# Two-layer transformer: causal attention, memory cross-attention and convolved gated feed-forward

A Trainium2 kernel in raw Bass, and a series of changes to it. Each change is traced through the code, then its result is given.

The kernel runs two layers, each with a mix, a mem and an ffn sublayer, and streams its large weight matrices through a ring of four slabs. The sync engine loads a slab into `raw`, ScalarE makes `w_hi` and VectorE makes `w_lo`, and TensorE multiplies it into `acc`, which has two parities of two half-sequence banks. The semaphores `raw_landed`, `hi_ready`, `lo_ready` and `slab_used` order that ring. ScalarE and VectorE also evacuate PSUM and run the softmax steps, and VectorE forms the outputs `yg`, while GpSimd turns sums of squares in `stats` into reciprocal roots. All order between engines comes from counted semaphores; `LV` and `SV` shift the thresholds of the per-layer ones by the entries of `PER_LAYER`.

## The inputs

The reference program's inputs, by name, type and shape:

~~~text
x: float32 [1, 256, 2048]
mem: float32 [1, 256, 2048]
positions: int32 [1, 256]
w_in_ab: float32 [1, 2048, 6144]
w_out_ab: float32 [1, 2048, 2048]
w_in_c: float32 [1, 2048, 6160]
b_f: float32 [1, 16]
w_out_c: float32 [1, 2048, 2048]
g_mix_pre: float32 [2, 2048]
g_mix_post: float32 [2, 2048]
g_mem_kv: float32 [2, 2048]
g_mem_pre: float32 [2, 2048]
g_mem_post: float32 [2, 2048]
w_mq: float32 [2, 2048, 512]
w_mk: float32 [2, 2048, 512]
w_mv: float32 [2, 2048, 512]
w_mo: float32 [2, 512, 2048]
g_ffn_pre: float32 [2, 2048]
g_ffn_post: float32 [2, 2048]
w_up: float32 [2, 2048, 11264]
conv_w: float32 [2, 3, 11264]
conv_b: float32 [2, 11264]
w_down: float32 [2, 5632, 2048]
~~~

## The kernel

This version passes the check below. Parts that the changes do not touch are left out, as marked.

~~~python
from contextlib import ExitStack
import numpy as np
import concourse.bass as bass
from concourse import mybir
F32 = mybir.dt.float32
F32R = mybir.dt.float32r
I32 = mybir.dt.int32
ALU = mybir.AluOpType
ACT = mybir.ActivationFunctionType
AX = mybir.AxisListType
P = 128
D = 2048
SEQ = 256
HALF = 2
KT = D // P
HEADS = D // P
LAYERS = 2
MEM_HEADS = 4
MEM_KT = MEM_HEADS * P // P
D_FF = 5632
FF_KT = D_FF // P
N = 512
SLAB_KT = 2
RING = 4
AHEAD = 2
TAIL = 4
LEAD = 3
GS = KT // SLAB_KT
FF_GS = FF_KT // SLAB_KT
MEM_GS = MEM_KT // SLAB_KT
D_GROUPS = D // N
FF_GROUPS = D_FF // N
FF_TILES = 2 * FF_KT
CW = 3
EPS = 1e-6
SCALE = float(P) ** -0.5
MASKED = -1.0e30
GAINS = ("mix_pre", "mem_kv", "mem_pre", "ffn_pre")
ROT = P // 4
ROT_HALF = ROT // 2
# ... lines 41 to 48 left out
PHASE, LAYER_SLABS = layer_slabs()
TOTAL_SLABS = LAYERS * LAYER_SLABS
def build(nc, x, mem, positions, w_in_ab, w_out_ab, w_in_c, b_f, w_out_c,
# ... lines 52 to 56 left out
    with ctx:
        ARENA = 212 * 1024 - 4288
        arena = ctx.enter_context(nc.sbuf_tensor("arena", [P, ARENA // 4], F32))
# ... lines 60 to 85 left out
        KB = 1024
# ... lines 87 to 130 left out
        acc = ctx.enter_context(nc.psum_tensor("acc", [P, 2, HALF, N], F32))
        tp = ctx.enter_context(nc.psum_tensor("tp", [P, 2, N], F32))
        aux = ctx.enter_context(nc.psum_tensor("aux", [P, 2, N], F32))
        made = {}
        def sem(name):
            if name not in made:
                made[name] = ctx.enter_context(nc.semaphore(name))
            return made[name]
# ... lines 139 to 144 left out
        out_stored = sem("out_stored")
        PER_LAYER = dict(
            xT=11, a_hi=22, a_lo=22, x_sq=8, xc=4, rstd=1, y_half=4, y_sq=8, yc=6, y_rstd=2, yg_done=8,
            g_landed_0=32, g_landed_1=32, x_new=16,
            qk_t=8, qk_ev_a=8, qk_ev_d=8, qk_st_a=8, qk_st_d=8, v_ev_a=4, v_ev_d=4,
            tables_landed=96, conv_t=1, conv_st=1, s=16, s_max=32, row_max=16, exp=32, recip=16, p=32, p_t=16,
            p_st=16, o_t=16, o_hi=16, o_lo=16,
            mem_landed=64, mem_t=8, m_hi=16, m_lo=16, mem_sq=8, mc=4, m_rstd=1, m_ev_a=3, m_ev_d=3, mqk_t=2,
            mqk_st_a=2, mqk_st_d=2, ms=4, ms_max=4, m_max=4, m_exp=8, m_recip=4, mp=8, mp_t=4, mp_st=4, mo_t=4,
            mo_hi=4, mo_lo=4,
            u_t=22, u_ev_a=22, u_ev_d=22, tap_a=88, conv_done=176, silu=11, prod=11, hid_hi=11, hid_lo=11)
        def LS(layer, name):
            return sem(name)
        def LV(layer, name, value):
            return sem(name), value + layer * PER_LAYER.get(name, 0)
        def stat(row, a, b):
            return stats[:, row, a:b]
        NORM_STEPS = KT // SLAB_KT
        ITEMS = NORM_STEPS + LEAD
        def item(i):
            return (i % LEAD, (i // LEAD,)) if i < 2 * LEAD else (i - LEAD, (0, 1))
# ... lines 166 to 179 left out
        SUBS = []
        for L in range(LAYERS):
            SUBS += [("mix", L), ("mem", L), ("ffn", L)]
        PRE = {"mix": 0, "mem": 2, "ffn": 3}
        POST = {"mix": g_mix_post, "mem": g_mem_post, "ffn": g_ffn_post}
# ... lines 185 to 187 left out
        def S(sub, name):
            return sem(f"{sub[0]}_{name}")
        def SV(sub, name, value):
            before = 0 if (name, sub[0]) == ("x_new", "mix") else PER_LAYER.get(name, 0)
            return sem(f"{sub[0]}_{name}"), value + sub[1] * before
        def gain(sub, kt):
            return gT[:, PRE[sub[0]], sub[1], kt:kt + 1]
        def pair_heads(q):
            return (2 * q, 2 * q + 1) if 0 <= q < HEADS // 2 else ()
        def m_out(h):
            return acc[:, 0, h, 0:SEQ] if h < 2 else tp[:, h - 2, 0:SEQ]
        block = ctx.enter_context(nc.Block())
        @block.sync
        def _(sp):
            def slab(n, s, src):
                if not (isinstance(n, int) and n < RING):
                    sp.wait_ge(lo_ready, n - (RING - 1))
                sp.dma_start(raw[:, s], src.rearrange("(j p) n -> p j n", p=P)).then_inc(raw_landed[s], 16)
            def groups(n0, w, cols, slabs):
                for g, c0 in enumerate(cols):
# ... lines 208 to 222 left out
            for L in range(LAYERS):
# ... lines 224 to 236 left out
                if L:
                    sp.wait_ge(slab_used, n0)
                small = LS(L, "tables_landed")
                sp.dma_start(masks[:, 0, :], causal_mask).then_inc(small, 16)
# ... lines 241 to 282 left out
        def _(act):
            def split(n, s):
                act.wait_ge(raw_landed[s], landed(n, s))
                if not (isinstance(n, int) and n < RING):
                    act.wait_ge(slab_used, n - (RING - 1))
                act.activation(w_hi[:, s], raw[:, s], ACT.Copy).then_inc(hi_ready, 1)
            def landed(n, s):
                if isinstance(n, int):
                    return 16 * (n // RING + 1)
                return (n - s) * (16 // RING) + 16
            def ahead(n, s=None):
                if isinstance(n, int) and n + AHEAD >= TOTAL_SLABS:
                    return
                split(n + AHEAD, (n + AHEAD) % RING if s is None else (s + AHEAD) % RING)
            def norm_hi(sub, i):
                act.wait_ge(*SV(sub, "xT", i + 1))
                for j in range(SLAB_KT):
                    bank, kt, cols = item_tile(i, j)
                    act.activation(a_hi[:, kt, cols], bank, ACT.Copy, scale=gain(sub, kt)).then_inc(S(sub, "a_hi"), 1)
            squared = {"last": None}
            def square(src, h, c, at, scratch, done):
                row, k = at
                if squared["last"]:
                    act.wait_ge(squared["last"], squared[squared["last"].name])
                act.activation(scratch[:], src, ACT.Square, scale=float(D) ** -0.5,
                               accum_out=stats[:, row, k + 2 * c + h:k + 2 * c + h + 1]).then_inc(done, 1)
                squared["last"] = done
                squared[done.name] = squared.get(done.name, 0) + 1
            def x_squares(sub, c):
                for h in range(HALF):
                    square(x_sb[:, h, c * N:(c + 1) * N], h, c, (0, 0), junk, S(sub, "x_sq"))
            def gain_chunk(sub, g):
                if g >= 2:
                    act.wait_ge(*SV(sub, "yg_done", y_count(sub, g - 2, 1)))
                elif prev_sub(sub):
                    act.wait_ge(*SV(prev_sub(sub), "yg_done", y_count(prev_sub(sub), 2 + g, 1)))
                row = POST[sub[0]][sub[1]:sub[1] + 1, g * N:(g + 1) * N]
                act.dma_start(g_post[:, g % 2, :], row.to_broadcast([P, N]))\
                    .then_inc(S(sub, f"g_landed_{g % 2}"), 16)
            def start(sub, n):
                split(n + 2, (n + 2) % RING)
                norm_hi(sub, 2)
                split(n + 3, (n + 3) % RING)
                for i in range(LEAD, 2 * LEAD + 1):
                    norm_hi(sub, i)
                for s in range(2, GS):
                    split(n + s + 2, (n + s + 2) % RING)
                    if 2 * LEAD + s - 1 < ITEMS:
                        norm_hi(sub, 2 * LEAD + s - 1)
                    if 2 <= s < 2 + D_GROUPS:
                        x_squares(sub, s - 2)
                    if s in (GS - 2, GS - 1):
                        gain_chunk(sub, s - (GS - 2))
            def y_square(sub, g, h, n_done):
                if n_done is None:
                    act.wait_ge(*SV(sub, "y_half", TAIL if g == D_GROUPS - 1 else TAIL - MEM_GS))
                else:
                    act.wait_ge(slab_used, n_done)
                over = sub[0] == "ffn" and (g, h) != (D_GROUPS - 1, 1)
                square(acc[:, g % 2, h, :], h, g, (3, 0), junk_ffn if over else junk, S(sub, "y_sq"))
            def tail(sub, after, e):
                ahead(e - 4)
                ahead(e - 3)
                if sub[0] == "mem":
                    y_square(sub, 2, 0, None)
                y_square(sub, 3, 0, None)
                ahead(e - 2)
                if sub[0] == "mem":
                    y_square(sub, 2, 1, e - MEM_GS)
                if after:
                    norm_hi(after, 0)
                ahead(e - 1)
                if after:
                    norm_hi(after, 1)
                y_square(sub, 3, 1, e)
            split(0, 0)
            split(1, 1)
            for L in range(LAYERS):
# ... lines 361 to 368 left out
                def qk_evac(G, par):
                    act.wait_ge(slab_used, G * GS + (n0 + PHASE["qkv"] + GS))
                    act.wait_ge(*SV(mix, "rstd", 1))
                    if not (isinstance(G, int) and G < 2):
                        act.wait_ge(*LV(L, "qk_t", G - 1))
                    act.activation(qk_stage[:, par, 0, :], acc[:, par, 0, :], ACT.Copy,
                                   scale=stat(1, 0, 1)).then_inc(LS(L, "qk_ev_a"), 1)
                def qk_store(G):
                    act.wait_ge(*LV(L, "qk_t", G + 1))
# ... lines 378 to 387 left out
                if L == 0:
                    act.wait_ge(sem("angles"), 1)
                    act.activation(sin_t[:], ang[:, 4], ACT.Sin).then_inc(sem("tables"), 1)
                    act.activation(cos_t[:], ang[:, 5], ACT.Sin, bias=half_pi[:], scale=-1.0).then_inc(sem("tables"), 1)
                qk_group(1, 1, n + GS)
                with act.Fori(1, 4) as i:
                    for k in range(2):
                        qk_group(i * 2 + k, k, i * (2 * GS) + (n + k * GS))
                def v_evac(vg):
                    act.wait_ge(slab_used, n0 + PHASE["qkv"] + (9 + vg) * GS)
                    act.activation(v_sb[:, 0, vg * N:(vg + 1) * N], acc[:, vg % 2, 0, :], ACT.Copy,
                                   scale=stat(1, 0, 1)).then_inc(LS(L, "v_ev_a"), 1)
                def load_mem(c):
                    act.dma_start(mem_in[:], mem[0, :, c * N:(c + 1) * N].rearrange("(h p) n -> p h n", p=P))\
                        .then_inc(LS(L, "mem_landed"), 16)
                def mem_step(q):
# ... lines 404 to 408 left out
                    if r in (1, 2):
                        m = 2 * c + r - 1
                        act.wait_ge(*LV(L, "mem_t", m + 1))
                        for j in range(SLAB_KT):
                            kt = SLAB_KT * m + j
                            act.activation(m_hi[:, kt, :], tp[:, m % 2, j * SEQ:(j + 1) * SEQ], ACT.Copy,
                                           scale=gT[:, 1, L, kt:kt + 1]).then_inc(LS(L, "m_hi"), 1)
                    if r == 2:
                        for h in range(HALF):
# ... lines 418 to 421 left out
                for vg in range(4):
                    for s in range(GS):
# ... lines 424 to 430 left out
                        if L and vg == 1 and s == 2:
                            act.wait_ge(*LV(L, "tables_landed", 16 * 8))
                            act.activation(wf_hi[:], wf_raw[:], ACT.Copy).then_inc(LS(L, "wf_hi"), 1)
                        if L and vg == 2 and s == 4:
                            act.wait_ge(*LV(L, "fg", 3))
                            act.activation(fabs[:], fabs[:], ACT.Exp, scale=-1.0).then_inc(LS(L, "fe"), 1)
                            act.wait_ge(*LV(L, "fe", 1))
                            act.activation(fabs[:], fabs[:], ACT.Ln, bias=1.0).then_inc(LS(L, "fe"), 1)
                        mem_step((vg - 1) * GS + s)
                        ahead(n + (8 + vg) * GS + s)
                def o_hi(h):
                    act.wait_ge(*LV(L, "o_t", h + 1))
                    act.activation(a_hi[:, h, :], acc[:, 1, h % 2, 0:SEQ], ACT.Copy).then_inc(LS(L, "o_hi"), 1)
                def probs(h):
                    act.wait_ge(*LV(L, "row_max", h + 1))
                    o = 8 * (h % 4)
                    for t, (a, b) in enumerate(((0, W0), (W0, W0 + W1))):
                        act.activation(prob[:, h % 4, a:b], prob[:, h % 4, a:b], ACT.Exp,
                                       bias=stats[:, 2, o + 2 + t:o + 3 + t],
                                       accum_out=stats[:, 2, o + 4 + t:o + 5 + t]).then_inc(LS(L, "exp"), 1)
                def prob_store(h):
                    act.wait_ge(*LV(L, "p_t", h + 1))
                    if h >= 2:
                        act.wait_ge(*LV(L, "o_t", h - 1))
                    act.activation(probT[:, h % 2, :], aux[:, h % 2, 0:W0 + W1], ACT.Copy).then_inc(LS(L, "p_st"), 1)
                def attend_first(q):
                    for h in pair_heads(q - 2):
                        o_hi(h)
                    for h in pair_heads(q):
                        probs(h)
                def attend_last(q):
                    for h in pair_heads(q - 1):
                        prob_store(h)
                n = n0 + PHASE["mk"]
                for s in range(GS):
                    if s == 0:
                        v_evac(3)
                    attend_first(s)
                    ahead(n + s)
                    attend_last(s)
                def y_group(sub, g, s, slabs, n):
                    if g and s == 0:
                        for h in range(HALF):
                            y_square(sub, g - 1, h, n + g * slabs)
                    if 1 <= g < D_GROUPS - 1 and s == 1:
                        gain_chunk(sub, g + 1)
                def m_evac(n_done, par, dst, scale, done):
                    act.wait_ge(slab_used, n_done)
                    act.activation(dst[:, 0, :], acc[:, par, 0, :], ACT.Copy, scale=scale).then_inc(done, 1)
                def m_store(k, dst):
                    act.wait_ge(*LV(L, "mqk_t", k + 1))
                    act.activation(dst[:, 0:2, :], aux[:, 0, :].rearrange("p (a b) -> p a b", a=2), ACT.Copy)\
                        .then_inc(LS(L, "mqk_st_a"), 1)
                n = n0 + PHASE["out"]
                for g in range(D_GROUPS):
                    for s in range(GS):
                        y_group(mix, g, s, GS, n)
                        if g * GS + s >= D_GROUPS * GS - TAIL:
                            continue
                        if g == 0:
                            if s == 0:
                                act.wait_ge(*LV(L, "m_rstd", 1))
                                m_evac(n, 0, mk_stage, stat(1, 2, 3), LS(L, "m_ev_a"))
                            if s == 0:
                                attend_last(GS)
                            attend_first(GS + s)
                            if s == 4:
                                m_store(0, mkT)
                        ahead(n + g * GS + s)
                n = n0 + PHASE["mq"]
                tail(mix, mm, n)
                start(mm, n)
                def m_probs(h):
                    act.wait_ge(*LV(L, "m_max", h + 1))
                    for t in range(HALF):
                        act.activation(mprob[:, h, t * SEQ:(t + 1) * SEQ], tp[:, h % 2, t * SEQ:(t + 1) * SEQ],
                                       ACT.Exp, scale=SCALE, bias=stats[:, 2, 8 * h + 2 + t:8 * h + 3 + t],
                                       accum_out=stats[:, 2, 8 * h + 4 + t:8 * h + 5 + t])\
                            .then_inc(LS(L, "m_exp"), 1)
                def m_prob_store(h):
                    act.wait_ge(*LV(L, "mp_t", h + 1))
                    act.activation(mprobT[:, h, :], aux[:, h % 2, :], ACT.Copy).then_inc(LS(L, "mp_st"), 1)
                n = n0 + PHASE["mv"]
                for s in range(GS):
                    if s == 0:
                        act.wait_ge(*SV(mm, "rstd", 1))
                        m_evac(n, 0, mq_stage, stat(1, 0, 1), LS(L, "m_ev_a"))
                    if s == 1:
                        m_store(1, mqT)
                    if s >= 4:
                        m_prob_store(s - 4)
                    if 2 <= s < 2 + MEM_HEADS:
                        m_probs(s - 2)
                    ahead(n + s)
                m_evac(n + GS, 1, mv_sb, stat(1, 2, 3), LS(L, "m_ev_a"))
                for h in range(MEM_HEADS):
                    act.wait_ge(*LV(L, "mo_t", h + 1))
                    act.activation(a_hi[:, h, :], m_out(h), ACT.Copy).then_inc(LS(L, "mo_hi"), 1)
                n = n0 + PHASE["mo"]
                for g in range(2):
                    for s in range(MEM_GS):
                        y_group(mm, g, s, MEM_GS, n)
                        if g * MEM_GS + s < D_GROUPS * MEM_GS - TAIL:
                            ahead(n + g * MEM_GS + s)
                        if (g, s) == (1, 1):
                            for h in range(HALF):
                                y_square(mm, 1, h, n + 2 * MEM_GS)
                            gain_chunk(mm, 3)
                n = n0 + PHASE["up"]
                tail(mm, ffn, n)
                start(ffn, n)
                def u_evac(k, G, dst, par):
                    act.wait_ge(slab_used, G * GS + (n0 + PHASE["up"] + GS))
                    if not (isinstance(G, int) and G < 2):
                        act.wait_ge(*LV(L, "u_t", G - 1))
                    act.activation(dst[:, 0, :], acc[:, par, 0, :], ACT.Copy, scale=stat(1, 0, 1))\
                        .then_inc(LS(L, "u_ev_a"), 1)
                def conv_tap(G, src, dst, par, i):
# ... lines 549 to 551 left out
                    for j in range(4):
                        c = i * 4 + (j + par * FF_KT)
                        act.activation(dst[:, j, :], src[:, j // 2, (j % 2) * SEQ:(j % 2 + 1) * SEQ], ACT.Identity,
                                       scale=tap(CW - 1, c), bias=tap(CW, c)).then_inc(LS(L, "tap_a"), 1)
                def tap(t, c):
                    return convT[:, t, bass.ds(c, 1)]
# ... lines 558 to 560 left out
                def hid_hi_part(i):
                    act.wait_ge(*LV(L, "prod", i + 1))
                    act.activation(hid_hi[:, bass.ds(i * 4, 4), :], conv_val[:], ACT.Copy).then_inc(LS(L, "hid_hi"), 1)
                def val_tail(i, q):
                    if q == 0:
# ... lines 566 to 596 left out
        def _(dve):
            def split(n, s):
                dve.wait_ge(hi_ready, n + 1)
                dve.tensor_tensor(w_lo[:, s], raw[:, s], w_hi[:, s].bitcast(F32), ALU.subtract).then_inc(lo_ready, 1)
            def ahead(n, s=None):
                if isinstance(n, int) and n + AHEAD >= TOTAL_SLABS:
                    return
                split(n + AHEAD, (n + AHEAD) % RING if s is None else (s + AHEAD) % RING)
# ... lines 605 to 615 left out
            def norm_lo(sub, i):
                dve.wait_ge(*SV(sub, "a_hi", SLAB_KT * (i + 1)))
                for j in range(SLAB_KT):
                    bank, kt, cols = item_tile(i, j)
                    dve.scalar_tensor_tensor(out=a_lo[:, kt, cols], in0=bank, scalar=gain(sub, kt),
                                             in1=a_hi[:, kt, cols].bitcast(F32),
                                             op0=ALU.mult, op1=ALU.subtract).then_inc(S(sub, "a_lo"), 1)
            def y_gain(sub, g, h):
                dve.wait_ge(*SV(sub, f"g_landed_{g % 2}", 16 * (g // 2 + 1)))
                dve.wait_ge(*SV(sub, "y_sq", y_count(sub, g, h)))
                dve.tensor_tensor(yg[:, h, g * N:(g + 1) * N], acc[:, g % 2, h, :], g_post[:, g % 2, :], ALU.mult)\
                    .then_inc(S(sub, "yg_done"), 1)
            def start(sub, n):
                norm_add(sub, 3)
                norm_add(sub, 4)
                split(n + 2, (n + 2) % RING)
                norm_lo(sub, 2)
                norm_add(sub, 5)
                norm_lo(sub, 3)
                norm_add(sub, 6)
                norm_lo(sub, 4)
                split(n + 3, (n + 3) % RING)
                norm_lo(sub, 5)
                norm_add(sub, 7)
                norm_lo(sub, 6)
                for s in range(2, GS):
                    if 2 * LEAD + s < ITEMS:
                        norm_add(sub, 2 * LEAD + s)
                    split(n + s + 2, (n + s + 2) % RING)
                    if 2 * LEAD + s - 1 < ITEMS:
                        norm_lo(sub, 2 * LEAD + s - 1)
            def tail(sub, after, e):
                ahead(e - 4)
                ahead(e - 3)
                if sub[0] == "mem":
                    y_gain(sub, 2, 0)
                y_gain(sub, 3, 0)
                if after:
                    for i in range(LEAD):
                        norm_add(after, i)
                ahead(e - 2)
                if sub[0] == "mem":
                    y_gain(sub, 2, 1)
                if after:
                    norm_lo(after, 0)
                ahead(e - 1)
                if after:
                    norm_lo(after, 1)
                y_gain(sub, 3, 1)
            dve.memset(minus_half[:], -0.5).then_inc(sem("consts"), 1)
            dve.memset(half_pi[:], float(np.pi / 2)).then_inc(sem("consts"), 1)
            dve.wait_ge(sem("gain_t"), 1)
            dve.tensor_copy(gT[:].rearrange("p a l k -> p (a l k)"), aux[:, 0, 0:P]).then_inc(sem("gain_st"), 1)
            split(0, 0)
            split(1, 1)
            for L in range(LAYERS):
# ... lines 672 to 706 left out
                def qk_evac(G, par):
                    dve.wait_ge(slab_used, G * GS + (n0 + PHASE["qkv"] + GS))
                    dve.wait_ge(*SV(mix, "rstd", 1))
                    if not (isinstance(G, int) and G < 2):
# ... lines 711 to 743 left out
                def v_evac(vg):
                    dve.wait_ge(slab_used, n0 + PHASE["qkv"] + (9 + vg) * GS)
                    dve.tensor_scalar(v_sb[:, 1, vg * N:(vg + 1) * N], acc[:, vg % 2, 1, :], stat(1, 1, 2), None,
                                      ALU.mult).then_inc(LS(L, "v_ev_d"), 1)
                def mem_step(q):
                    if 0 <= q < 4 * D_GROUPS and q % 4 in (1, 2):
                        m = 2 * (q // 4) + q % 4 - 1
                        dve.wait_ge(*LV(L, "m_hi", SLAB_KT * (m + 1)))
                        for j in range(SLAB_KT):
                            kt = SLAB_KT * m + j
                            dve.scalar_tensor_tensor(out=m_lo[:, kt, :], in0=tp[:, m % 2, j * SEQ:(j + 1) * SEQ],
                                                     scalar=gT[:, 1, L, kt:kt + 1], in1=m_hi[:, kt, :].bitcast(F32),
                                                     op0=ALU.mult, op1=ALU.subtract).then_inc(LS(L, "m_lo"), 1)
                for vg in range(4):
                    for s in range(GS):
# ... lines 759 to 769 left out
                        if L and vg == 1 and s == 6:
                            fg = LS(L, "fg")
                            dve.wait_ge(*LV(L, "fg_mm", 1))
                            dve.tensor_copy(fabs[:], aux[0:HEADS, 1, 0:SEQ]).then_inc(LS(L, "fg_st"), 1)
                            dve.wait_ge(*LV(L, "fg_st", 1))
                            dve.tensor_tensor(fones[:], aux[0:HEADS, 0, 0:SEQ], fabs[:], ALU.mult).then_inc(LS(L, "fg_st"), 1)
                            dve.wait_ge(*LV(L, "fg_st", 2))
                            dve.tensor_scalar(fz[:], fones[:], bf_sb[:], None, ALU.add).then_inc(fg, 1)
# ... lines 778 to 801 left out
                def scores(h):
                    mask = 1 if (L == 0 and h < HEADS // 2) else 0
                    if h == 0:
                        dve.wait_ge(*LV(L, "tables_landed", 16 * (8 if L else 6)))
                    if h >= 4:
                        dve.wait_ge(*LV(L, "p_t", h - 3))
                    dve.wait_ge(*LV(L, "s", h + 1))
                    o = 8 * (h % 4)
                    for t, (a, b) in enumerate(((0, W0), (W0, W0 + W1))):
                        dve.tensor_tensor_reduce(prob[:, h % 4, a:b], tp[:, h % 2, a:b], masks[:, mask, a:b],
                                                 SCALE, 3.0 * MASKED, ALU.add, ALU.max,
                                                 stats[:, 2, o + t:o + t + 1]).then_inc(LS(L, "s_max"), 1)
                    dve.wait_ge(*LV(L, "s_max", 2 * (h + 1)))
                    dve.tensor_scalar(stats[:, 2, o + 2:o + 4], stats[:, 2, o:o + 2], -1.0, None, ALU.mult)\
                        .then_inc(LS(L, "row_max"), 1)
# ... lines 817 to 823 left out
                                          stats[:, 2, o + 6 + t:o + 7 + t], None, ALU.mult)\
                            .then_inc(LS(L, "p"), 1)
                def o_lo(h):
                    dve.wait_ge(*LV(L, "o_hi", h + 1))
                    dve.tensor_tensor(a_lo[:, h, :], acc[:, 1, h % 2, 0:SEQ], a_hi[:, h, :].bitcast(F32),
                                      ALU.subtract).then_inc(LS(L, "o_lo"), 1)
                def attend_first(q):
                    for h in pair_heads(q):
                        scores(h)
                    for h in pair_heads(q - 2):
                        o_lo(h)
                def attend_last(q):
                    for h in pair_heads(q):
                        normalise(h)
                n = n0 + PHASE["mk"]
                for s in range(GS):
                    if s == 0:
                        v_evac(3)
                    attend_first(s)
                    ahead(n + s)
                    attend_last(s)
                def m_evac(n_done, par, dst, scale, done):
                    dve.wait_ge(slab_used, n_done)
                    dve.tensor_scalar(dst[:, 1, :], acc[:, par, 1, :], scale, None, ALU.mult).then_inc(done, 1)
                def m_store(k, dst):
                    dve.wait_ge(*LV(L, "mqk_t", k + 1))
                    dve.tensor_copy(dst[:, 2:4, :], aux[:, 1, :].rearrange("p (a b) -> p a b", a=2))\
                        .then_inc(LS(L, "mqk_st_d"), 1)
# ... lines 852 to 882 left out
                def m_normalise(h):
                    o = 8 * h
                    dve.wait_ge(*LV(L, "m_exp", 2 * (h + 1)))
                    dve.reciprocal(stats[:, 2, o + 6:o + 8], stats[:, 2, o + 4:o + 6]).then_inc(LS(L, "m_recip"), 1)
                    dve.wait_ge(*LV(L, "m_recip", h + 1))
# ... lines 888 to 892 left out
                for s in range(GS):
                    if s == 0:
                        dve.wait_ge(*SV(mm, "rstd", 1))
                        m_evac(n, 0, mq_stage, stat(1, 1, 2), LS(L, "m_ev_d"))
                    if s == 1:
# ... lines 898 to 904 left out
                for h in range(MEM_HEADS):
                    dve.wait_ge(*LV(L, "mo_hi", h + 1))
                    dve.tensor_tensor(a_lo[:, h, :], m_out(h), a_hi[:, h, :].bitcast(F32), ALU.subtract)\
                        .then_inc(LS(L, "mo_lo"), 1)
                n = n0 + PHASE["mo"]
                for g in range(2):
                    for s in range(MEM_GS):
                        if g and s == 0:
                            for h in range(HALF):
                                y_gain(mm, g - 1, h)
                        ahead(n + g * MEM_GS + s)
                for h in range(HALF):
                    y_gain(mm, 1, h)
                n = n0 + PHASE["up"]
                tail(mm, ffn, n)
                start(ffn, n)
                def u_evac(G, dst, par):
                    dve.wait_ge(slab_used, G * GS + (n0 + PHASE["up"] + GS))
                    if not (isinstance(G, int) and G < 2):
                        dve.wait_ge(*LV(L, "u_t", G - 1))
                    dve.tensor_scalar(dst[:, 1, :], acc[:, par, 1, :], stat(1, 1, 2), None, ALU.mult)\
                        .then_inc(LS(L, "u_ev_d"), 1)
# ... lines 927 to 991 left out
        def _(pool):
            def two(at):
                row, k = at
                return lambda h=None: stats[:, row, k:k + 2] if h is None else stats[:, row, k + h:k + h + 1]
            def rstd(layer, row, at, to, chain, done):
                g = [two((row, at + 2 * c)) for c in range(D_GROUPS)]
                t = [two((1, 16 + 2 * k)) for k in range(3)]
                pool.tensor_tensor(t[0](), g[0](), g[1](), ALU.add).then_inc(chain, 1)
                pool.wait_ge(chain, 4 * layer + 1)
                pool.tensor_tensor(t[1](), t[0](), g[2](), ALU.add).then_inc(chain, 1)
                pool.wait_ge(chain, 4 * layer + 2)
                pool.tensor_tensor(t[0](), t[1](), g[3](), ALU.add).then_inc(chain, 1)
                pool.wait_ge(chain, 4 * layer + 3)
                pool.tensor_scalar(t[2](), t[0](), EPS, None, ALU.add).then_inc(chain, 1)
                pool.wait_ge(chain, 4 * layer + 4)
                pool.tensor_tensor(two((1, to))(), t[2](), minus_half[:], ALU.pow).then_inc(done, 1)
            def y_rstd(sub):
                g = [two((3, 2 * c)) for c in range(D_GROUPS)]
                t = [two((1, 22 + 2 * k)) for k in range(4)]
                chain, c0 = SV(sub, "yc", 0)
                pool.wait_ge(*SV(sub, "y_sq", y_count(sub, 1, 1)))
                pool.tensor_tensor(t[0](), g[0](), g[1](), ALU.add).then_inc(chain, 1)
                pool.wait_ge(chain, c0 + 1)
                pool.tensor_scalar(t[1](), t[0](), EPS, None, ALU.add).then_inc(chain, 1)
                pool.wait_ge(chain, c0 + 2)
                for h in range(HALF):
                    pool.wait_ge(*SV(sub, "y_sq", y_count(sub, 2, h)))
                    pool.tensor_tensor(t[2](h), t[1](h), g[2](h), ALU.add).then_inc(chain, 1)
                    pool.wait_ge(chain, c0 + 3 + 2 * h)
                    pool.wait_ge(*SV(sub, "y_sq", y_count(sub, 3, h)))
                    pool.tensor_tensor(t[3](h), t[2](h), g[3](h), ALU.add).then_inc(chain, 1)
                    pool.wait_ge(chain, c0 + 4 + 2 * h)
                    pool.tensor_tensor(two((1, 4))(h), t[3](h), minus_half[:, 0:1], ALU.pow)\
                        .then_inc(S(sub, "y_rstd"), 1)
            def x_rstd(sub):
                pool.wait_ge(*SV(sub, "x_sq", HALF * 4))
                rstd(sub[1], 0, 0, 0, S(sub, "xc"), S(sub, "rstd"))
            pool.wait_ge(sem("consts"), 2)
            for L in range(LAYERS):
                x_rstd(("mix", L))
                pool.wait_ge(*LV(L, "mem_sq", HALF * 4))
                rstd(L, 0, 8, 2, LS(L, "mc"), LS(L, "m_rstd"))
                y_rstd(("mix", L))
                x_rstd(("mem", L))
                y_rstd(("mem", L))
                x_rstd(("ffn", L))
                y_rstd(("ffn", L))
        @block.tensor
        def _(pe):
            def half_slab(h, slot, par, k0, kts, hi, lo, ready=None):
                rows = slice(h * P, (h + 1) * P)
                o = acc[:, par, h, :]
# ... lines 1044 to 1051 left out
            def slab(n, slot, par, k0, kts, hi, lo, ready=None):
                pe.wait_ge(lo_ready, n + 1)
                for h in range(HALF):
                    last = half_slab(h, slot, par, k0, kts, hi, lo, ready if h == 0 else None)
                last.then_inc(slab_used, 1)
# ... lines 1057 to 1078 left out
            def start(sub, n):
                for s in range(LEAD):
                    pe.wait_ge(lo_ready, n + s + 1)
                    half_slab(0, (n + s) % RING, 0, SLAB_KT * s, KT, a_hi, a_lo, a_ready(sub, s))
                    if s >= 1:
                        norm_turn(sub, LEAD + s - 1)
                for s in range(LEAD):
                    half_slab(1, (n + s) % RING, 0, SLAB_KT * s, KT, a_hi, a_lo, a_ready(sub, LEAD + s))\
                        .then_inc(slab_used, 1)
                    if s == 0:
                        norm_turn(sub, 2 * LEAD - 1)
                    norm_turn(sub, 2 * LEAD + s)
                for s in range(LEAD, GS):
                    slab(n + s, (n + s) % RING, 0, SLAB_KT * s, KT, a_hi, a_lo, a_ready(sub, LEAD + s))
                    if LEAD + s + 3 < ITEMS:
                        norm_turn(sub, LEAD + s + 3)
            def tail(sub, after, e, kts, hi, lo):
                per = kts // SLAB_KT
                for h in range(HALF):
                    for k in range(TAIL):
                        at = D_GROUPS * per - TAIL + k
                        g, s = at // per, at % per
                        if h == 0:
                            if s == 0:
                                y_free(sub, g)
                            pe.wait_ge(lo_ready, e - TAIL + k + 1)
                        last = half_slab(h, (e - TAIL + k) % RING, g % 2, SLAB_KT * s, kts, hi, lo)
                        last.then_inc(slab_used if h else S(sub, "y_half"), 1)
                        if h and k and after:
                            norm_turn(after, k - 1)
# ... lines 1109 to 1113 left out
            pe.wait_ge(small_landed, 16 * 5)
            pe.transpose(aux[:, 0, 0:P], gain_in[:], ident[:]).then_inc(sem("gain_t"), 1)
            pe.wait_ge(sem("gain_st"), 1)
            for i in range(LEAD):
                norm_turn(SUBS[0], i)
            for L in range(LAYERS):
# ... lines 1120 to 1148 left out
                for vg in range(4):
# ... lines 1150 to 1154 left out
                    for s in range(GS):
# ... lines 1156 to 1171 left out
                        if 0 <= q < 4 * D_GROUPS and q % 4 in (0, 1):
# ... lines 1173 to 1178 left out
                            if m >= 2:
                                pe.wait_ge(*LV(L, "m_lo", SLAB_KT * (m - 1)))
                            transposes(lambda j, h: tp[:, m % 2, j * SEQ + h * P:j * SEQ + (h + 1) * P],
                                       lambda j, h: mem_in[:, h, (2 * (m % 2) + j) * P:(2 * (m % 2) + j + 1) * P],
# ... lines 1183 to 1188 left out
                def scores(h):
                    q, k = slots(h)
                    if h == 0 and L:
                        pe.wait_ge(*LV(L, "fbias", 1))
                    if h >= 2:
                        pe.wait_ge(*LV(L, "s_max", 2 * (h - 1)))
                    for t, (a, b) in enumerate(((0, W0), (W0, W0 + W1))):
                        o = tp[:, h % 2, a:b]
                        last = pe.matmul(o, qkT[:, q, t * P:(t + 1) * P], qkT[:, k, 0:b - a], start=True, stop=(L == 0))
                        if L:
                            last = pe.matmul(o, sel[:, h:h + 1].to_broadcast([P // 2, P]), fb[:, 0:b - a],
                                             start=False, stop=True)
                    last.then_inc(LS(L, "s"), 1)
# ... lines 1202 to 1218 left out
                    pe.matmul(o[:, P:SEQ], v_sb[:, 1, cols], probT[:, h % 2, SEQ:SEQ + P], start=False, stop=True)\
                        .then_inc(LS(L, "o_t"), 1)
                n = n0 + PHASE["mk"]
                pe.wait_ge(*LV(L, "v_ev_a", 3))
                pe.wait_ge(*LV(L, "v_ev_d", 3))
                pe.wait_ge(*LV(L, "m_lo", KT))
                for s in range(GS):
                    for h in pair_heads(s):
                        scores(h)
                    for h in pair_heads(s - 2):
                        values(h)
                    slab(n + s, s % RING, 0, SLAB_KT * s, KT, m_hi, m_lo)
                    for h in pair_heads(s - 1):
                        turn_probs(h)
                def m_turn(k, src):
                    pe.wait_ge(*LV(L, "m_ev_a", 1 + k))
                    pe.wait_ge(*LV(L, "m_ev_d", 1 + k))
                    transposes(lambda j, h: aux[:, j // 2, (j % 2) * SEQ + h * P:(j % 2) * SEQ + (h + 1) * P],
                               lambda j, h: src[:, h, j * P:(j + 1) * P], 4, LS(L, "mqk_t"))
                n = n0 + PHASE["out"]
                for g in range(D_GROUPS):
                    y_free(mix, g)
                    for s in range(GS):
                        if g == 0:
# ... lines 1243 to 1246 left out
                            if s == 0:
                                pe.wait_ge(*LV(L, "m_ev_a", 1))
                                pe.wait_ge(*LV(L, "m_ev_d", 1))
                            if s == 3:
                                pe.wait_ge(*LV(L, "p_st", HEADS))
# ... lines 1252 to 1268 left out
                def m_scores(h):
# ... lines 1270 to 1272 left out
                    if h >= 2:
                        pe.wait_ge(*LV(L, "m_exp", 2 * (h - 1)))
                    for t in range(HALF):
                        last = pe.matmul(tp[:, h % 2, t * SEQ:(t + 1) * SEQ], mqT[:, h, t * P:(t + 1) * P], mkT[:, h, :],
                                         start=True, stop=True)
                    last.then_inc(LS(L, "ms"), 1)
                def m_turn_probs(h):
                    pe.wait_ge(*LV(L, "mp", 2 * (h + 1)))
                    if h >= 2:
                        pe.wait_ge(*LV(L, "mp_st", h - 1))
                    for t in range(HALF):
                        for b in range(HALF):
                            last = pe.transpose(aux[:, h % 2, b * SEQ + t * P:b * SEQ + (t + 1) * P],
                                                mprob[:, h, t * SEQ + b * P:t * SEQ + (b + 1) * P], ident[:])
                    last.then_inc(LS(L, "mp_t"), 1)
                n = n0 + PHASE["mv"]
                for s in range(GS):
                    if s == 1:
                        m_turn(1, mq_stage)
                    if 2 <= s < 2 + MEM_HEADS:
                        m_scores(s - 2)
                    if s >= 4:
                        m_turn_probs(s - 4)
                    slab(n + s, s % RING, 1, SLAB_KT * s, KT, m_hi, m_lo)
                pe.wait_ge(*LV(L, "m_ev_a", 3))
                pe.wait_ge(*LV(L, "m_ev_d", 3))
                for h in range(MEM_HEADS):
                    pe.wait_ge(*LV(L, "mp_st", h + 1))
                    if h >= 2:
                        pe.wait_ge(*LV(L, "m_exp", 2 * MEM_HEADS))
                    for b in range(HALF):
                        last = pe.matmul(m_out(h), mv_sb[:, b, h * P:(h + 1) * P], mprobT[:, h, b * SEQ:(b + 1) * SEQ],
                                         start=(b == 0), stop=(b == 1))
                    last.then_inc(LS(L, "mo_t"), 1)
                n = n0 + PHASE["mo"]
                pe.wait_ge(*LV(L, "mo_lo", MEM_HEADS))
                for g in range(2):
                    for s in range(MEM_GS):
                        k = g * MEM_GS + s
                        slab(n + k, k % RING, g % 2, SLAB_KT * s, MEM_KT, a_hi, a_lo)
                n = n0 + PHASE["up"]
                tail(mm, ffn, n, MEM_KT, a_hi, a_lo)
                start(ffn, n)
                def u_free(G):
                    if not (isinstance(G, int) and G < 2):
                        pe.wait_ge(*LV(L, "u_ev_a", G - 1))
                        pe.wait_ge(*LV(L, "u_ev_d", G - 1))
                def u_turn(G, src, dst):
                    pe.wait_ge(*LV(L, "u_ev_a", G + 1))
# ... lines 1322 to 1353 left out
def tables():
# ... lines 1355 to 1364 left out
    def pair(m):
        return np.concatenate([m[:P, :W0], m[P:, :W1]], axis=1).astype(np.float32)
    return (np.eye(P, dtype=np.float32), np.tile(inv_freq.astype(np.float32), (P, 1)), pair(plain), pair(more))
_INS = ["x", "mem", "positions", "w_in_ab", "w_out_ab", "w_in_c", "b_f", "w_out_c",
# ... lines 1369 to 1371 left out
def kernel(**inputs):
# ... lines 1373 to 1378 left out
    for name, a in named:
        arrays[f"in_{name}"] = a
        args.append(nc.dram_tensor(f"in_{name}", a.shape, mybir.dt.from_np(a.dtype), kind="ExternalInput").ap())
    out = nc.dram_tensor("out_0", (1, SEQ, D), F32, kind="ExternalOutput").ap()
# ... lines 1383 to 1386 left out
~~~

## The check

Each version is built for the chip and then run in the instruction-level simulator with its race detector on. The run must end, and the outputs must be finite and agree with the reference within bounds. A version can fail by a data race (a PSUM bank conflict among them), a semaphore race, a deadlock, NaN or inf, wrong values, a read of memory that it has not written, or a refusal by the build. The simulator fills memory that was never written with NaN and refuses most reads of bytes that still belong to an earlier tile.

## Change 1, to the kernel above

This one passes the check and is taken as given; some later changes start from it.

~~~diff
--- before.py
+++ after.py
@@ -151,7 +151,7 @@
             p_st=16, o_t=16, o_hi=16, o_lo=16,
             mem_landed=64, mem_t=8, m_hi=16, m_lo=16, mem_sq=8, mc=4, m_rstd=1, m_ev_a=3, m_ev_d=3, mqk_t=2,
             mqk_st_a=2, mqk_st_d=2, ms=4, ms_max=4, m_max=4, m_exp=8, m_recip=4, mp=8, mp_t=4, mp_st=4, mo_t=4,
-            mo_hi=4, mo_lo=4,
+            mo_hi=4, mo_lo=4, mv_half=1,
             u_t=22, u_ev_a=22, u_ev_d=22, tap_a=88, conv_done=176, silu=11, prod=11, hid_hi=11, hid_lo=11)
         def LS(layer, name):
             return sem(name)
@@ -342,8 +342,12 @@
                 square(acc[:, g % 2, h, :], h, g, (3, 0), junk_ffn if over else junk, S(sub, "y_sq"))
             def tail(sub, after, e):
                 ahead(e - 4)
+                if sub[0] == "mem":
+                    for h in range(HALF):
+                        y_square(sub, 1, h, e - 2 * MEM_GS)
                 ahead(e - 3)
                 if sub[0] == "mem":
+                    gain_chunk(sub, 3)
                     y_square(sub, 2, 0, None)
                 y_square(sub, 3, 0, None)
                 ahead(e - 2)
@@ -466,8 +470,8 @@
                     if s == 0:
                         v_evac(3)
                     attend_first(s)
+                    attend_last(s)
                     ahead(n + s)
-                    attend_last(s)
                 def y_group(sub, g, s, slabs, n):
                     if g and s == 0:
                         for h in range(HALF):
@@ -522,7 +526,8 @@
                     if 2 <= s < 2 + MEM_HEADS:
                         m_probs(s - 2)
                     ahead(n + s)
-                m_evac(n + GS, 1, mv_sb, stat(1, 2, 3), LS(L, "m_ev_a"))
+                act.wait_ge(*LV(L, "mv_half", 1))
+                act.activation(mv_sb[:, 0, :], acc[:, 1, 0, :], ACT.Copy, scale=stat(1, 2, 3)).then_inc(LS(L, "m_ev_a"), 1)
                 for h in range(MEM_HEADS):
                     act.wait_ge(*LV(L, "mo_t", h + 1))
                     act.activation(a_hi[:, h, :], m_out(h), ACT.Copy).then_inc(LS(L, "mo_hi"), 1)
@@ -532,10 +537,6 @@
                         y_group(mm, g, s, MEM_GS, n)
                         if g * MEM_GS + s < D_GROUPS * MEM_GS - TAIL:
                             ahead(n + g * MEM_GS + s)
-                        if (g, s) == (1, 1):
-                            for h in range(HALF):
-                                y_square(mm, 1, h, n + 2 * MEM_GS)
-                            gain_chunk(mm, 3)
                 n = n0 + PHASE["up"]
                 tail(mm, ffn, n)
                 start(ffn, n)
@@ -646,6 +647,9 @@
                         norm_lo(sub, 2 * LEAD + s - 1)
             def tail(sub, after, e):
                 ahead(e - 4)
+                if sub[0] == "mem":
+                    for h in range(HALF):
+                        y_gain(sub, 1, h)
                 ahead(e - 3)
                 if sub[0] == "mem":
                     y_gain(sub, 2, 0)
@@ -913,8 +917,6 @@
                             for h in range(HALF):
                                 y_gain(mm, g - 1, h)
                         ahead(n + g * MEM_GS + s)
-                for h in range(HALF):
-                    y_gain(mm, 1, h)
                 n = n0 + PHASE["up"]
                 tail(mm, ffn, n)
                 start(ffn, n)
@@ -1293,23 +1295,31 @@
                         m_scores(s - 2)
                     if s >= 4:
                         m_turn_probs(s - 4)
-                    slab(n + s, s % RING, 1, SLAB_KT * s, KT, m_hi, m_lo)
-                pe.wait_ge(*LV(L, "m_ev_a", 3))
-                pe.wait_ge(*LV(L, "m_ev_d", 3))
-                for h in range(MEM_HEADS):
-                    pe.wait_ge(*LV(L, "mp_st", h + 1))
-                    if h >= 2:
-                        pe.wait_ge(*LV(L, "m_exp", 2 * MEM_HEADS))
-                    for b in range(HALF):
+                    if s < GS - 2:
+                        slab(n + s, s % RING, 1, SLAB_KT * s, KT, m_hi, m_lo)
+                for h in range(HALF):
+                    for s in (GS - 2, GS - 1):
+                        pe.wait_ge(lo_ready, n + s + 1)
+                        last = half_slab(h, s % RING, 1, SLAB_KT * s, KT, m_hi, m_lo)
+                        if h:
+                            last.then_inc(slab_used, 1)
+                    if h == 0:
+                        last.then_inc(LS(L, "mv_half"), 1)
+                pe.wait_ge(*LV(L, "m_exp", 2 * MEM_HEADS))
+                for b in range(HALF):
+                    pe.wait_ge(*LV(L, ("m_ev_a", "m_ev_d")[b], 3))
+                    for h in range(MEM_HEADS):
+                        pe.wait_ge(*LV(L, "mp_st", h + 1))
                         last = pe.matmul(m_out(h), mv_sb[:, b, h * P:(h + 1) * P], mprobT[:, h, b * SEQ:(b + 1) * SEQ],
                                          start=(b == 0), stop=(b == 1))
-                    last.then_inc(LS(L, "mo_t"), 1)
+                        if b:
+                            last.then_inc(LS(L, "mo_t"), 1)
                 n = n0 + PHASE["mo"]
-                pe.wait_ge(*LV(L, "mo_lo", MEM_HEADS))
                 for g in range(2):
                     for s in range(MEM_GS):
                         k = g * MEM_GS + s
-                        slab(n + k, k % RING, g % 2, SLAB_KT * s, MEM_KT, a_hi, a_lo)
+                        slab(n + k, k % RING, g % 2, SLAB_KT * s, MEM_KT, a_hi, a_lo,
+                             LV(L, "mo_lo", SLAB_KT * s + 1))
                 n = n0 + PHASE["up"]
                 tail(mm, ffn, n, MEM_KT, a_hi, a_lo)
                 start(ffn, n)
~~~

## Change 2, on top of change 1

~~~diff
--- before.py
+++ after.py
@@ -195,7 +195,7 @@
         def pair_heads(q):
             return (2 * q, 2 * q + 1) if 0 <= q < HEADS // 2 else ()
         def m_out(h):
-            return acc[:, 0, h, 0:SEQ] if h < 2 else tp[:, h - 2, 0:SEQ]
+            return (tp if h < 2 else aux)[:, h % 2, 0:SEQ]
         block = ctx.enter_context(nc.Block())
         @block.sync
         def _(sp):
@@ -537,6 +537,10 @@
                         y_group(mm, g, s, MEM_GS, n)
                         if g * MEM_GS + s < D_GROUPS * MEM_GS - TAIL:
                             ahead(n + g * MEM_GS + s)
+                        if (g, s) == (1, 1):
+                            for h in range(HALF):
+                                y_square(mm, 1, h, n + 2 * MEM_GS)
+                            gain_chunk(mm, 3)
                 n = n0 + PHASE["up"]
                 tail(mm, ffn, n)
                 start(ffn, n)
@@ -917,6 +921,8 @@
                             for h in range(HALF):
                                 y_gain(mm, g - 1, h)
                         ahead(n + g * MEM_GS + s)
+                for h in range(HALF):
+                    y_gain(mm, 1, h)
                 n = n0 + PHASE["up"]
                 tail(mm, ffn, n)
                 start(ffn, n)
~~~

The change places `m_out` in `tp` and `aux`, and adds mem group-1 `y_square` and `y_gain` calls and a mem group-3 `gain_chunk` call to the `mo` phase. Two things are to be checked: whether `y_sq`, `g_landed_1` and `yg_done` advance per layer by exactly their `PER_LAYER` counts given the calls in `tail`, and whether earlier readers of `tp` and `aux` finish before `m_out` overwrites them.

After the diff ScalarE squares group 1 of mem twice per layer: in the `mo` loop at `(g, s) == (1, 1)`, and again in `tail` after `ahead(e - 4)`. `y_sq` and `yg_done` rise by ten against 8, and `g_landed_1` by 48 against 32.

`square` puts group 1's sums in `stats[:, 3, 2:4]`. In the first layer the first pair brings `y_sq` to 4. GpSimd's `y_rstd` then passes its wait for half (1, 1) and adds `g[0]()` and `g[1]()`, the second being those columns. The repeat in `tail` waits on `slab_used` and, through `squared["last"]`, on ScalarE's own `y_sq`; GpSimd raises neither. Its write of `stats[:, 3, 2:3]` is unordered against that read. VectorE's repeated `y_gain` also meets a reloaded `g_post`, but it stands behind a `w_lo` split that needs the `w_hi` split issued directly before this square.

For `m_out`, `m_exp` at 8 covers the reads of `tp` in `m_probs`, and `mp_st` at 3 and 4 covers those of `aux` in `m_prob_store`. The race on `stats` stands.

Verdict: it fails with a data race.

Result: the version failed with a data race.

~~~text
RaceCondition: Single-core race (core 0)
WRITE(stats_106) without proper synchronization with prior op READ(stats_106) which is Pool instruction #29, but this WRITE is only synchronized with Pool instructions through #28.
Prior Instruction I-7835 :  PL TensorTensor wait:S[mem_y_sq]>=4 out=[dt.float32@stats_106_set+54:[[128, 128], [1, 2]]] in=[dt.float32@stats_106_set+96:[[128, 128], [1, 2]], dt.float32@stats_106_set+98:[[128, 128], [1, 2]]] op=AluOpType.add  update:S[mem_yc]++1
Current Instruction I-2405 : ACT Activation wait:S[mem_y_sq]>=4 out=[dt.float32@junk_96_set:[[512, 128], [1, 512]], dt.float32@stats_106_set+98:[[128, 128], [1, 1]]] in=[dt.float32@acc_set+1024:[[2048, 128], [1, 512]], 0, 0.02209708691207961, 0] func=ActivationFunctionType.Square  update:S[mem_y_sq]++1
~~~

## Change 3, on top of change 1

This one passes the check and is taken as given; a later change starts from it.

~~~diff
--- before.py
+++ after.py
@@ -195,7 +195,7 @@
         def pair_heads(q):
             return (2 * q, 2 * q + 1) if 0 <= q < HEADS // 2 else ()
         def m_out(h):
-            return acc[:, 0, h, 0:SEQ] if h < 2 else tp[:, h - 2, 0:SEQ]
+            return (tp if h < 2 else aux)[:, h % 2, 0:SEQ]
         block = ctx.enter_context(nc.Block())
         @block.sync
         def _(sp):
@@ -458,7 +458,7 @@
                         act.wait_ge(*LV(L, "o_t", h - 1))
                     act.activation(probT[:, h % 2, :], aux[:, h % 2, 0:W0 + W1], ACT.Copy).then_inc(LS(L, "p_st"), 1)
                 def attend_first(q):
-                    for h in pair_heads(q - 2):
+                    for h in pair_heads(q - 3):
                         o_hi(h)
                     for h in pair_heads(q):
                         probs(h)
@@ -470,8 +470,8 @@
                     if s == 0:
                         v_evac(3)
                     attend_first(s)
+                    ahead(n + s)
                     attend_last(s)
-                    ahead(n + s)
                 def y_group(sub, g, s, slabs, n):
                     if g and s == 0:
                         for h in range(HALF):
@@ -495,9 +495,9 @@
                             if s == 0:
                                 act.wait_ge(*LV(L, "m_rstd", 1))
                                 m_evac(n, 0, mk_stage, stat(1, 2, 3), LS(L, "m_ev_a"))
+                            attend_first(GS + s)
                             if s == 0:
                                 attend_last(GS)
-                            attend_first(GS + s)
                             if s == 4:
                                 m_store(0, mkT)
                         ahead(n + g * GS + s)
@@ -834,7 +834,7 @@
                 def attend_first(q):
                     for h in pair_heads(q):
                         scores(h)
-                    for h in pair_heads(q - 2):
+                    for h in pair_heads(q - 3):
                         o_lo(h)
                 def attend_last(q):
                     for h in pair_heads(q):
@@ -1227,9 +1227,9 @@
                 for s in range(GS):
                     for h in pair_heads(s):
                         scores(h)
+                    slab(n + s, s % RING, 0, SLAB_KT * s, KT, m_hi, m_lo)
                     for h in pair_heads(s - 2):
                         values(h)
-                    slab(n + s, s % RING, 0, SLAB_KT * s, KT, m_hi, m_lo)
                     for h in pair_heads(s - 1):
                         turn_probs(h)
                 def m_turn(k, src):
~~~

## Change 4, on top of change 1

~~~diff
--- before.py
+++ after.py
@@ -195,7 +195,7 @@
         def pair_heads(q):
             return (2 * q, 2 * q + 1) if 0 <= q < HEADS // 2 else ()
         def m_out(h):
-            return acc[:, 0, h, 0:SEQ] if h < 2 else tp[:, h - 2, 0:SEQ]
+            return (tp if h < 2 else aux)[:, h % 2, 0:SEQ]
         block = ctx.enter_context(nc.Block())
         @block.sync
         def _(sp):
@@ -526,8 +526,7 @@
                     if 2 <= s < 2 + MEM_HEADS:
                         m_probs(s - 2)
                     ahead(n + s)
-                act.wait_ge(*LV(L, "mv_half", 1))
-                act.activation(mv_sb[:, 0, :], acc[:, 1, 0, :], ACT.Copy, scale=stat(1, 2, 3)).then_inc(LS(L, "m_ev_a"), 1)
+                m_evac(n + GS, 1, mv_sb, stat(1, 2, 3), LS(L, "m_ev_a"))
                 for h in range(MEM_HEADS):
                     act.wait_ge(*LV(L, "mo_t", h + 1))
                     act.activation(a_hi[:, h, :], m_out(h), ACT.Copy).then_inc(LS(L, "mo_hi"), 1)
~~~

The change places `m_out` in `tp` and `aux`, and evacuates ScalarE's half of `mv_sb` through `m_evac` on `slab_used` instead of `mv_half`. Two things are to be checked: whether the `m_exp` and `mp_st` waits cover the last reads of each `tp` and `aux` bank that `m_out` overwrites, and whether `slab_used` reaches `n + GS` without TensorE first needing the third `m_ev_a`.

`m_out(0)` and `m_out(1)` are now `tp[:, 0]` and `tp[:, 1]`, and `m_out(2)` and `m_out(3)` are `aux[:, 0]` and `aux[:, 1]`. With `N = 512` fp32 each is its own 2 KiB bank, so no `start` clears another open group. `m_probs` reads `tp[:, h % 2]` twice per head; TensorE waits for all eight, `m_exp` at `2 * MEM_HEADS`, before the first matmul. `m_prob_store(h)` reads `aux[:, h % 2]`, with heads 2 and 3 last; `mp_st` at 3 and 4 precedes the `start` matmul on each `aux` bank.

`m_evac` waits for `slab_used` at `n + GS`. Slabs 0 to 5 bring it to `n + 6`, and half 1 of slabs 6 and 7 adds the last two. In this phase, before those matmuls, TensorE waits on `m_ev_a` only through `m_turn(1, mq_stage)`, at 2, which ScalarE gives at `s == 0`. The wait for 3 follows the half-slabs, so there is no circle. The Trainium skill's TensorE page says matmuls complete in program order, so `acc[:, 1, 0, :]` is complete when ScalarE reads it.

Verdict: it passes the check.

Result: the version passed the check.

## Change 5, on top of change 3

~~~diff
--- before.py
+++ after.py
@@ -151,7 +151,7 @@
             p_st=16, o_t=16, o_hi=16, o_lo=16,
             mem_landed=64, mem_t=8, m_hi=16, m_lo=16, mem_sq=8, mc=4, m_rstd=1, m_ev_a=3, m_ev_d=3, mqk_t=2,
             mqk_st_a=2, mqk_st_d=2, ms=4, ms_max=4, m_max=4, m_exp=8, m_recip=4, mp=8, mp_t=4, mp_st=4, mo_t=4,
-            mo_hi=4, mo_lo=4, mv_half=1,
+            mo_hi=4, mo_lo=4,
             u_t=22, u_ev_a=22, u_ev_d=22, tap_a=88, conv_done=176, silu=11, prod=11, hid_hi=11, hid_lo=11)
         def LS(layer, name):
             return sem(name)
~~~

The change removes the `mv_half=1` entry from `PER_LAYER` and leaves every increment of and wait on that semaphore in place. Two things are to be checked: whether ScalarE's `LV(L, "mv_half", 1)` wait in each layer requires that layer's own increment, and whether `acc[:, 1, 0, :]` is complete when ScalarE copies it into `mv_sb` in every layer.

`LV` returns `value + layer * PER_LAYER.get(name, 0)`, so without the entry `LV(L, "mv_half", 1)` is 1 in both layers. `LS` returns the same semaphore for both, and TensorE adds one per layer, after half 0 of slabs `GS - 2` and `GS - 1`. In the first layer the count starts at 0 and the wait needs that layer's increment. In the second it already stands at 1, so the wait passes at once.

There ScalarE's other waits just before the copy are in `m_prob_store(3)`, for the `mp_t` of `m_turn_probs(3)`, and in `ahead(n + 7)`, whose `split` waits for `slab_used` at `n + 6`. Slab 5 supplies that count, and TensorE issues `m_turn_probs(3)` ahead of its half-slab loop. Half 0 of slabs 6 and 7, k-tiles 12 to 15, is written to `acc[:, 1, 0, :]` after both.

So ScalarE may read that bank while TensorE is still writing it. The Trainium skill's PSUM page makes two engines on one bank and quadrant a collision, and `mv_sb[:, 0, :]` can lack those four tiles' terms.

Verdict: it fails with a data race.

Result: the version failed with a data race.

~~~text
PsumBankConflict: PSUM bank conflict (core 0): Activation READ(acc) and the earlier PE WRITE(acc) both use PSUM bank 2, partitions 0-31, and nothing orders them: the earlier instruction is PE instruction #7825 and engine Activation is only synchronized with PE instructions through #7819. Two engines may not access one 2048-byte PSUM bank within the same 32-partition quadrant at the same time, reads included and whether or not their bytes overlap (here partitions 0-127 on PE and 0-127 on Activation): the bank is one single-ported RAM per partition and the hardware does not arbitrate. On trn2 the NEFF runs to completion and NRT reports TRAINIUM_NC_ERROR_TYPE_PSUM_COLLISION (NRT_EXEC_COMPLETED_WITH_ERR, code 1004), a colliding read can return corrupted data and a colliding Activation or DVE write is mostly dropped; measured for every pairing of a PE write, an Activation read or write and a DVE read or write in one block, clean across quadrants and across banks. Order the two with a semaphore wait, or put them on different banks. (neuron-cc's scheduler fences such pairs, in a pass concourse does not run; Tile serializes the accesses to each PSUM bank.)
[cut]
~~~
